# A change to a kernel

A Trainium2 kernel in raw Bass. Each change is traced through the code before it is run; then its result is given, and at the end why.

## The inputs

From the reference program:

~~~python
D_MODEL = 1024
BATCH = 1
SEQ = 256
DEPTH = 2
F32 = jnp.float32
RMS_EPS = 1e-6
NEG = -1e30
N_ATTN_HEADS = 8
ATTN_HEAD_DIM = 64
ATTN_WIDTH = N_ATTN_HEADS * ATTN_HEAD_DIM
REL_BUCKETS = 32
REL_MAX_DIST = 1024
SSD_HEADS = 24
SSD_HEAD_DIM = 64
SSD_INNER = SSD_HEADS * SSD_HEAD_DIM
SSD_GROUPS = 4
SSD_STATE = 128
SSD_CONV = 4
SSD_CHUNK = 128
SSD_XBC = SSD_INNER + 2 * SSD_GROUPS * SSD_STATE
SWA_KV_HEADS = 2
SWA_WINDOW = 128
SWA_BLOCK = 128
GDN_HEADS = 12
GDN_HEAD_DIM = 128
GDN_INNER = GDN_HEADS * GDN_HEAD_DIM
GDN_CONV = 4
GDN_CHUNK = 64
MOBA_BLOCK = 256
MOBA_TOPK = 3
MOBA_QBLOCK = 128
FFN_DIM = 2816
FFN_CONV = 3
MIX_WIDTH = SSD_INNER + ATTN_WIDTH
AB_SIZES = (SSD_INNER, SSD_XBC, SSD_HEADS, ATTN_WIDTH, SWA_KV_HEADS * ATTN_HEAD_DIM, SWA_KV_HEADS * ATTN_HEAD_DIM)
AB_COLS = sum(AB_SIZES)
AB_SPLITS = tuple(int(v) for v in np.cumsum(AB_SIZES)[:-1])
CD_COLS = sum(CD_SIZES)
CD_SPLITS = tuple(int(v) for v in np.cumsum(CD_SIZES)[:-1])
~~~

The reference program's inputs, by name, type and shape:

~~~text
x: float32 [1, 256, 1024]
c: float32 [1, 1024]
rel_bias: float32 [32, 8]
norm_w: float32 [2, 4, 1024]
ada_w: float32 [2, 1024, 6144]
ada_b: float32 [2, 6144]
ab_w_in: float32 [1, 1024, 4888]
ab_w_out: float32 [1, 2048, 1024]
ssd_conv_w: float32 [1, 4, 2560]
ssd_conv_b: float32 [1, 2560]
ssd_dt_bias: float32 [1, 24]
ssd_a_log: float32 [1, 24]
ssd_d: float32 [1, 24]
ssd_norm_w: float32 [1, 1536]
swa_sinks: float32 [1, 8]
cd_w_in: float32 [1, 1024, 7704]
cd_w_out: float32 [1, 2048, 1024]
gdn_conv_w: float32 [1, 4, 4608]
gdn_dt_bias: float32 [1, 12]
gdn_a_log: float32 [1, 12]
gdn_norm_w: float32 [1, 128]
ffn_w_up: float32 [2, 1024, 5632]
ffn_conv_w: float32 [2, 3, 5632]
ffn_conv_b: float32 [2, 5632]
ffn_w_down: float32 [2, 2816, 1024]
~~~

## The kernel

This version passes the check below. Parts that the changes do not touch are left out, as marked.

~~~python
from contextlib import ExitStack
import numpy as np
import concourse.bass as bass
from concourse import mybir
F32 = mybir.dt.float32
F32R = mybir.dt.float32r
ACT = mybir.ActivationFunctionType
ALU = mybir.AluOpType
AX = mybir.AxisListType
ds = bass.ds
P = 128
D_MODEL, SEQ = 1024, 256
DT = D_MODEL // P
NB = SEQ // P
AH, AD = 8, 64
SSD_H, SSD_P, SSD_G = 24, 64, 4
HPG = SSD_H // SSD_G
GH, GD, GC = 12, 128, 64
# ... lines 19 to 21 left out
XBC_T, ZT, GQ_T, MIX_T = 20, 12, 36, 16
# ... lines 23 to 30 left out
PARTS, UNITS = layout()
# ... lines 32 to 39 left out
PRM, PRM_COLS = {}, 0
for _name, _rows in (("c", 8), ("ada_b", 96), ("norm", 64), ("conv0_w", 80), ("conv0_b", 20), ("ssd_norm", 12),
                     ("conv1_w", 144), ("gdn_norm", 1), ("up_w", 264), ("up_b", 88)):
    PRM[_name] = PRM_COLS
    PRM_COLS += _rows
# ... lines 45 to 51 stand in the diff
                  ("ident_chunk", 64), ("pick", 255), ("four", 8), ("mod_four", 4)):
    CST[_name] = CST_COLS
    CST_COLS += _n
CST_FIRST = CST["ones"]
def constants():
    c = np.zeros((P, CST_COLS), np.float32)
    p, f = np.arange(P)[:, None], np.arange(P)[None, :]
    put = lambda name, v: c.__setitem__((slice(None), slice(CST[name], CST[name] + v.shape[1])), v)
    put("ident", np.eye(P))
    put("ident_wrap", np.eye(P)[:, :64])
    put("ones", np.ones((P, P)))
    put("triu", p <= f)
    put("triu_chunk", (p <= f) & (p // GC == f // GC))
    put("same_chunk", p // GC == f // GC)
    put("keep", np.where(f >= p, -NEG, NEG))
# ... lines 67 to 73 stand in the diff
    put("four", p % 32 // 4 == np.arange(8)[None, :])
    put("mod_four", p % 4 == np.arange(4)[None, :])
    put("pick", np.broadcast_to(np.arange(255) == 127, (P, 255)))
    put("eps", np.full((P, 2), EPS_COL))
    return c
# ... lines 79 to 89 left out
def build(nc, w_dram, ada_dram, x_dram, prm_dram, row_dram, cst_dram, bucket_dram, rel_dram, scratch, out_dram):
    with ExitStack() as ctx:
        sem = lambda name: ctx.enter_context(nc.semaphore(name))
        cursor = [-(-nc.sbuf_base // 32) * 32]
        def sb(name, shape, dt=F32, at=None):
            size = int(np.prod(shape[1:])) * 4
            off = cursor[0] if at is None else at
            t = nc.alloc_sbuf_tensor_at(name, [P] + list(shape[1:]), dt, offset=off)
            if at is None:
                cursor[0] += -(-size // 32) * 32
            return t
# ... lines 101 to 104 left out
        KB = 1024
# ... lines 106 to 111 left out
        cst = sb("cst", [P, CST_COLS])
# ... lines 113 to 118 left out
        at_hi, at_lo = region(22 * KB), region(22 * KB)
        a_hi = sb("a_hi", [P, 22, SEQ], F32R, at=at_hi)
        a_lo = sb("a_lo", [P, 22, SEQ], F32R, at=at_lo)
        arena = region(78 * KB)
# ... lines 123 to 133 left out
        conv1 = sb("conv1", [P, GQ_T, SEQ], at=arena)
# ... lines 135 to 175 left out
        y_mix = sb("y_mix", [P, ZT, SEQ], at=arena)
        NS = NB * GH
        v_tok = sb("v_tok", [P, NB, GH, GD], at=arena + 48 * KB)
        k_tok = sb("k_tok", [P, NB, GH, GD], at=arena + 36 * KB)
        attn_t = sb("attn_t", [P, NS, GC], at=arena + 60 * KB)
        state = sb("state", [P, GH, GD], at=arena + 72 * KB)
        dec = sb("dec", [P, NS, GC], at=at_lo + 12 * KB)
        sys_t = sb("sys_t", [P, NS, GC], at=arena + 72 * KB)
# ... lines 184 to 189 stand in the diff
        k_junk = sb("k_junk", [P, 4, GD], at=at_hi)
        resid = sb("resid", [P, 2, 2, 4, GD], at=at_hi)
        v_new = sb("v_new", [P, 2, 3, 4, GD], at=at_lo)
        o_tok = sb("o_tok", [P, NB, GH, GD], at=extra)
        o_sq = sb("o_sq", [P, 3, 4, GD], at=at_hi + 8 * KB)
        o_t = sb("o_t", [P, 3, 4, P], at=arena)
        PB = [ctx.enter_context(nc.psum_tensor(f"proj{i}", [P, 512], F32)) for i in range(4)]
        AB = [ctx.enter_context(nc.psum_tensor(f"acc{i}", [P, 512], F32)) for i in range(4)]
        BANKS = PB + AB
        ada_ps = AB[3]
        def C(name, a=0, n=None, p0=0, p1=P):
            n = n or 128
            return cst[p0:p1, CST[name] + a:CST[name] + a + n]
# ... lines 203 to 206 left out
        in_landed = [sem(f"in_landed{i}") for i in range(6)]
        ada_early = sem("ada_early")
        ada_mids, ada_late = sem("ada_mids"), sem("ada_late")
        bias_vec_stored, hankel_landed, out_stored = sem("bias_vec_stored"), sem("hankel_landed"), sem("out_stored")
        w_landed = [sem(f"w_landed{i}") for i in range(4)]
        ada_landed = [sem(f"ada_landed{i}") for i in range(8)]
        w_rounded, w_split, w_used = sem("w_rounded"), sem("w_split"), sem("w_used")
        ada_rows_mm, ada_copied = sem("ada_rows_mm"), sem("ada_copied")
        ada_terms, ada_added, mods_read = sem("ada_terms"), sem("ada_added"), sem("mods_read")
        act_step, dve_step = sem("act_step"), sem("dve_step")
        prm_turned, prm_ready, c_ready = (sem(n) for n in ("prm_turned", "prm_ready", "c_ready"))
        vec_mm, vec_copied = sem("vec_mm"), sem("vec_copied")
        gain_made, g_spread, g_copied = (sem(n) for n in ("gain_made", "g_spread", "g_copied"))
        y_first, y_sqd, y_part, y_root, y_scaled, x_ready = (
            sem(n) for n in ("y_first", "y_sqd", "y_part", "y_root", "y_scaled", "x_ready"))
        x_sq, x_part, x_root, x_diag, x_turned, h_plain, h_scaled, h_rounded, h_ready = (
            sem(n) for n in ("x_sq", "x_part", "x_root", "x_diag", "x_turned", "h_plain", "h_scaled", "h_rounded", "h_ready"))
        d_high, d_rows = sem("ssd_high"), sem("ssd_rows")
        z_silu = sem("z_silu")
        dt_read, conv_first, conv_taps, conv_done = (sem(n) for n in ("dt_read", "conv_first", "conv_taps", "conv_done"))
        copied = sem("copied")
        dt_copied, dt_turned, v0_copied, v0_turned = (sem(n) for n in ("dt_copied", "dt_turned", "v0_copied", "v0_turned"))
        up_first, up_taps, gelu_done, prod_done, g_rounded, g_ready = (
            sem(n) for n in ("up_first", "up_taps", "gelu_done", "prod_done", "g_rounded", "g_ready"))
        s_scored, s_biased, s_max, s_exp, s_norm = (sem(n) for n in ("s_scored", "s_biased", "s_max", "s_exp", "s_norm"))
        s_turned, s_copied, s_out, s_rounded, s_ready = (
# ... lines 233 to 245 stand in the diff
            sem(n) for n in ("gdn_decay_mm", "gdn_diff", "gdn_decay", "gdn_gram_mm", "gdn_gram"))
        i_off, i_y_mm, i_y, i_z_mm, i_zt_mm, i_inv = (
            sem(n) for n in ("inv_off", "inv_y_mm", "inv_y", "inv_z_mm", "inv_zt_mm", "inv_done"))
        g_scaled = sem("gdn_scaled")
# ... lines 250 to 256 stand in the diff
        freed = {}
        totals = {}
        for name, (n0, cnt) in PARTS.items():
            key = {"dt": (dt_read, 1), "conv": (conv_taps, 3), "up": (up_taps, 2)}.get(name[:-1], (copied, 1))
            if name[:-1] in ("out", "down"):
                continue
            for n in range(n0, n0 + cnt):
                at = totals.get(name[:-1] if key[1] > 1 else str(key[0]), 0) + key[1]
                totals[name[:-1] if key[1] > 1 else str(key[0])] = at
                freed[n] = (key[0], at, key[1])
# ... lines 267 to 273 stand in the diff
        def units(e, name, step):
            cnt = PARTS[name][1]
            for k in range(min(4, cnt)):
                step(k, 0, k)
            span = 8 if name[:-1] == "down" else 4
# ... lines 279 to 302 left out
        def S(name, a=0, n=48, p0=0, p1=P):
            names.setdefault(name, len(names))
            assert len(names) <= 34
            return small[p0:p1, names[name], a:a + n]
        NORM_AT = {"y_ms": 0, "y_part": 4, "y_rms": 6, "y_inv": 8, "x_ms": 10, "x_rms": 12, "x_inv": 14, "root_table": 16, "x_part": 17}
        M = lambda name, a, n: S("norm", NORM_AT[name] + a, n)
        def bc(ap, *shape):
            return ap.broadcast_to(list(shape))
# ... lines 311 to 331 left out
                return not 2 <= k < 14
            count = {"down0": 20}.get(name, 4)
            return k >= count if isinstance(k, int) else count <= 4
        V_BANK = (PB[0], PB[1])
# ... lines 336 to 341 stand in the diff
        block = ctx.enter_context(nc.Block())
        @block.sync
        def _(sp):
            def load_w(n, i=0):
# ... lines 346 to 361 left out
            def stream(n0, end):
                if end - n0 >= 4:
                    with sp.Fori(0, (end - n0) // 4) as i:
                        for j in range(4):
                            load_w(n0 + j, i)
                for n in range(n0 + (end - n0) // 4 * 4, end):
                    load_w(n)
            def hankel_load(v):
                src = bass.AP(tensor=scratch.tensor, offset=v * 384, ap=[[1, P], [768, AH], [1, SEQ]])
                sp.dma_start(biases[v][:, :, :], src).then_inc(hankel_landed, 16)
            sp.dma_start(prm_rows[:, :, :], prm_dram).then_inc(in_landed[0], 16)
            sp.dma_start(cst[:, 0:CST_FIRST], cst_dram[:, 0:CST_FIRST]).then_inc(in_landed[1], 16)
# ... lines 374 to 387 left out
            sp.dma_start(scratch, bias_vec[0:AH, :, :]).then_inc(bias_vec_stored, 16)
            sp.dma_start(rows[:, :], row_dram.broadcast_to([P, ROW_COLS])).then_inc(in_landed[3], 16)
            sp.dma_start(cst[:, CST_FIRST:CST_COLS], cst_dram[:, CST_FIRST:CST_COLS]).then_inc(in_landed[5], 16)
# ... lines 391 to 460 left out
        def _(pe):
            def mm(out, a, b, start=True, stop=True):
                return pe.matmul(out, a, b, start=start, stop=stop, skip_group_check=True)
# ... lines 464 to 496 left out
            def project_first(n, norm):
                both = (n, n + 1) if norm else (n,)
                for u in both:
                    if before[u] is not None:
                        s, at, _ = freed[before[u]]
                        pe.wait_ge(s, at)
                for t in range(8):
# ... lines 504 to 507 left out
                    for u in both:
                        hi, lo, _ = w_half(u, a)
# ... lines 510 to 520 left out
            def turn_dt(layer):
                bank = banks[PARTS[f"dt{layer}"][0]]
# ... lines 523 to 526 left out
            def project(name, some=None, done=0):
                n0 = PARTS[name][0]
                def step(k, i, j):
                    if isinstance(k, int) and k < done:
                        return
                    n = n0 + j
                    if name == "up0" and isinstance(k, int) and k == 3:
                        pe.wait_ge(mods_read, 3)
                    if before[n] is not None:
                        s, at, per = freed[before[n]]
                        pe.wait_ge(s, 4 * per * i + at)
                    for a in range(2):
                        pe.wait_ge(w_split, 8 * i + 2 * n + a + 1)
                        hi, lo, _ = w_half(n, a)
                        for q in range(4):
                            t = 4 * a + q
                            for p_, (u, v) in enumerate(((hi, h_hi), (hi, h_lo), (lo, h_hi))):
                                last = mm(banks[n][:, 0:SEQ], u[:, q], v[:, t], t == 0 and p_ == 0, t == 7 and p_ == 2)
                        last.then_inc(w_used, 1)
                    if name[:-1] == "conv" and isinstance(k, int) and k == 1:
                        turn_dt(int(name[-1]))
                    ada_with(name, k)
                if some is None:
                    units(pe, name, step)
                else:
                    for k in some:
                        step(k, 0, k)
            def project_values(some):
                n0, cnt = PARTS["v1"]
                for k in some:
                    if k == 0:
                        for n in (n0, n0 + 1):
                            s, at, _ = freed[before[n]]
                            pe.wait_ge(s, at)
                    for a in range(2):
                        pe.wait_ge(w_split, 2 * (n0 + k) + a + 1)
                        hi, lo, _ = w_half(n0 + k, a)
# ... lines 564 to 625 left out
                    last = mm(out[:, 0:P], tile[:, b * P:b * P + P], C("pick", P - 1 - col - b), start and b == 0, stop)
# ... lines 627 to 631 left out
            def keep_busy(post, name, count):
                n = PARTS[name][0]
                pe.wait_ge(g_copied, 2 * post + 2)
                s, at, _ = freed[before[n]]
# ... lines 636 to 719 left out
            def ssd():
# ... lines 721 to 725 left out
                for m in range(7):
                    bank = item(m)
                    for q in range(4):
                        t, b = 4 * (m % 3) + q, m // 3
                        src = conv0[:, t, b * P:b * P + P] if m < 6 else conv0[:, 12 + q, 0:P]
# ... lines 731 to 733 left out
                for b in range(NB):
                    bank = item(7 + b)
# ... lines 736 to 754 left out
                def decay_rows(n):
# ... lines 756 to 760 left out
                    pick = bc(four[0:64, h0 // 4 + 2 * b:h0 // 4 + 2 * b + 1], 64, P)
                    mm(AB[n % 2][:, :], pick, cum_rows[0:64, b].rearrange("p a b -> p (a b)")).then_inc(d_decay_mm, 1)
# ... lines 763 to 796 left out
            def stacks(out, a, b, m):
                for q in range(8):
                    for j in range(2):
                        r = row_half(j)
                        last = mm(out[r, q * GC:q * GC + GC], a[r, 8 * m + q], b[r, 8 * m + q] if b is not None else C("ident_chunk", 0, GC, r.start, r.stop))
                return last
            def query_lengths(n):
                pe.wait_ge(q_sqd, n + 1)
# ... lines 805 to 810 left out
                last.then_inc(q_summed, 1)
            def turn_keys(n):
                pe.wait_ge(conv_done, XBC_T + GQ_T)
                if n >= 4:
                    pe.wait_ge(k_copied, n - 3)
                    pe.wait_ge(k_sqd, 4 * n - 12)
# ... lines 817 to 820 left out
            def turn_values(n):
                if n < 4:
                    pe.wait_ge(k_copied, n + 3)
                    pe.wait_ge(k_sqd, 4 * n + 12)
# ... lines 825 to 836 left out
            def decays(n):
# ... lines 838 to 841 left out
                for q in range(4):
                    last = mm(AB[n % 4][:, q * P:q * P + P], bc(S("da", 4 * n + q, 1), P, P), C("triu_chunk"))
                last.then_inc(g_decay_mm, 1)
            def gram(m):
                for w, rhs in ((0, 12), (1, 0)):
                    for q in range(8):
                        b, h = (8 * m + q) // GH, (8 * m + q) % GH
                        for j in range(2):
                            t = slice(b * P + j * GC, b * P + j * GC + GC)
# ... lines 851 to 874 stand in the diff
                pe.wait_ge(g_scaled, 4)
                def states(n):
                    c, g = SCAN[n]
                    if not c:
# ... lines 879 to 889 left out
                def update(n):
# ... lines 891 to 896 left out
                    for q in range(4):
                        for e in range(2):
                            last = mm(BANKS[6 + n % 2][row_half(e), q * GD:q * GD + GD], k_tok[:, c // 2, 4 * g + q, e * GC:e * GC + GC], v_new[:, c % 2, g, q])
                    last.then_inc(c_u_mm, 1)
                def solve_and_read(n, m):
                    if n < len(SCAN):
# ... lines 903 to 909 stand in the diff
                        if n < len(SCAN):
                            h = 4 * g + q
                            rows_ = slice(0, P) if n else row_half(c)
                            last = mm(BANKS[2 + n % 2][row_half(c), q * GD:q * GD + GD], inv_t[rows_, c // 2 * GH + h], resid[rows_, c % 2, n % 2, q])
                            if q == 3:
                                last.then_inc(c_tr_mm, 1)
                        if m >= 0:
                            c_, g_ = SCAN[m]
                            h = 4 * g_ + q
                            last = mm(SCAN_O[m % 3][row_half(c_ + 1), q * GD:q * GD + GD], attn_t[:, c_ // 2 * GH + h],
# ... lines 920 to 922 left out
                pe.wait_ge(copied, last_copy["z1"])
# ... lines 924 to 1023 left out
        def _(act):
            chain = [0]
            def link(ins):
                chain[0] += 1
                ins.then_inc(act_step, 1)
                act.wait_ge(act_step, chain[0])
# ... lines 1030 to 1034 left out
            def round_half(n, a, i=0):
# ... lines 1036 to 1043 left out
                hi, _, src = w_half(n, a)
                act.activation(hi, src, ACT.Copy).then_inc(w_rounded, 1)
            def stream(name, before=None, after=None, some=None):
                n0, cnt = PARTS[name]
                def step(k, i, j):
                    n = n0 + j
                    if name in POSTS:
                        if isinstance(k, int) and k >= cnt - 2:
                            return
                        round_half(n + 2, 0, i)
                        round_half(n + 2, 1, i)
                        if isinstance(k, int) and k == cnt - 3:
                            round_half(n + 3, 0)
                            round_half(n + 3, 1)
                        if isinstance(k, int) and k == (11 if cnt == MIX_T else 17):
                            gain_rows(POSTS.index(name))
                        return
                    round_half(n + 2, 0, i)
                    if n in FIRST:
                        round_half(n + 2, 1)
                    if before is not None:
                        act.wait_ge(w_used, 8 * i + 2 * n + 2)
                        act.nop(nofuse=True)
                        before(k, i, j, banks[n][:, 0:SEQ])
                    if n not in FIRST:
                        round_half(n + 2, 1, i)
                    if after is not None and j:
                        after(k - 1, i, j - 1)
                if some is None:
                    units(act, name, step)
                else:
                    for k in some:
                        step(k, 0, k)
                if after is not None:
                    after(cnt - 1, 0, cnt - 1)
            def conv(layer):
                dst, base = convs[layer], layer * XBC_T
                cnt = (XBC_T, GQ_T)[layer]
                def first(k, i, j, ps):
# ... lines 1083 to 1090 left out
            def up(layer):
                base = 2 * FT * layer
                def first(k, i, j, ps):
# ... lines 1094 to 1170 left out
            def attention(layer):
# ... lines 1172 to 1196 left out
                for h in range(AH):
# ... lines 1198 to 1200 left out
                    act.activation(probs_t[:, h % 4], AB[h % 3][:, 0:384], ACT.Copy).then_inc(s_copied, 1)
# ... lines 1202 to 1212 left out
            def attention_out(layer, t):
                act.wait_ge(s_out, AH * layer + 2 * t + 2)
                act.activation(a_hi[:, 18 + t], O_BANK[t % 2][:, 0:SEQ], ACT.Copy).then_inc(s_rounded, 1)
            def gates(layer):
                n = 48 if layer == 0 else 24
                heads = (SSD_H, GH)[layer]
                act.wait_ge(gate_abs, layer + 1)
                act.activation(S("e", 0, n), S("abs", 0, n), ACT.Exp, scale=-1.0).then_inc(gate_exp, 1)
                act.activation(S("a", 0, heads), rows[:, ROW[f"a_log{layer}"]:ROW[f"a_log{layer}"] + heads], ACT.Exp).then_inc(gate_exp, 1)
# ... lines 1222 to 1224 left out
            def copy_z(k, i, j, ps):
                act.activation(zs[:, k], ps, ACT.Copy).then_inc(copied, 1)
            def z_to_silu(k, i, j, ps):
# ... lines 1228 to 1232 left out
            def ssd():
                flat = lambda ap: ap.rearrange("p a b -> p (a b)")
                def item(m, dst, width=512):
                    act.wait_ge(d_item_mm, m + 1)
                    act.activation(dst, AB[m % 4][:, 0:width], ACT.Copy).then_inc(d_item, 1)
# ... lines 1238 to 1246 left out
                act.activation(cum_t[0:64].rearrange("p a b -> p (a b)"), PB[2][0:64, P:3 * P], ACT.Copy).then_inc(d_high, 1)
# ... lines 1248 to 1282 left out
                for g in range(SSD_G):
                    stream("out0", some=(2 + g,))
                    act.wait_ge(d_mix, g + 1)
                    act.activation(a_hi[:, 3 * g:3 * g + 3], y_mix[:, 3 * g:3 * g + 3], ACT.Copy).then_inc(d_rounded, 1)
            def square(n):
                if n >= 3:
                    act.wait_ge(q_summed, n - 2)
                act.activation(q_sq[:, n % 3], conv1[:, 2 * n:2 * n + 2], ACT.Square).then_inc(q_sqd, 1)
            def key_squares(n):
                act.wait_ge(k_turned, n + 1)
                if n:
                    act.wait_ge(k_sqd, 4 * n)
                for q in range(4):
                    act.activation(k_junk[:, q], AB[n % 4][:, q * P:q * P + P], ACT.Square,
                                   accum_out=S("k_sum", 4 * n + q, 1)).then_inc(k_sqd, 1)
            def key_root():
                act.wait_ge(k_sqd, 24)
                act.activation(S("k_len", 0, 24), S("k_sum", 0, 24), ACT.Sqrt, bias=EPS).then_inc(k_root, 1)
# ... lines 1301 to 1305 left out
            def decays(n):
                flat = lambda ap: ap.rearrange("p a b -> p (a b)")
                act.wait_ge(g_diff, n + 1)
                act.activation(flat(egc[:, 4 * n:4 * n + 4]), AB[n % 4][:, :], ACT.Exp)
                d_ = flat(dec[:, 4 * n:4 * n + 4])
# ... lines 1311 to 1323 stand in the diff
                    if n >= 6:
                        act.wait_ge(o_sqd, 4 * n - 20)
                    for q in range(4):
                        act.activation(o_sq[r, g, q], bank[r, q * GD:q * GD + GD], ACT.Square,
                                       accum_out=S("o_rms", b * GH + 4 * g + q, 1, r.start, r.stop)).then_inc(o_sqd, 1)
                    act.activation(o_tok[r, b, 4 * g:4 * g + 4], bank[r, :].rearrange("p (a d) -> p a d", a=4),
                                   ACT.Copy).then_inc(c_o, 1)
# ... lines 1331 to 1333 left out
                for n, (g, b) in enumerate(OUT_STEPS):
# ... lines 1335 to 1337 left out
                    act.activation(a_hi[:, 4 * g:4 * g + 4, b * P:b * P + P], o_t[:, n % 3], ACT.Copy).then_inc(o_rounded, 1)
# ... lines 1339 to 1343 left out
            def values(k, i, j, ps):
                act.activation(v_rows[:, :], ps, ACT.Copy).then_inc(v0_copied, 1)
            def turned_values():
                act.wait_ge(v0_turned, 1)
                act.activation(att_v[:, :, 0:P], banks[PARTS["v0"][0]][:, SEQ:2 * SEQ].rearrange("p (b c) -> p b c", b=NB),
                               ACT.Copy).then_inc(copied, 1)
            def mixer(layer):
                stream(f"dt{layer}", lambda k, i, j, ps: act.activation(dt_rows[:, :], ps, ACT.Copy).then_inc(dt_copied, 1))
                conv(layer)
                query = lambda k, i, j, ps: act.activation(att_q[:, j], backwards(ps), ACT.Copy, scale=AD ** -0.5).then_inc(copied, 1)
# ... lines 1354 to 1415 left out
        def _(dve):
            chain = [0]
            def link(ins):
                chain[0] += 1
                ins.then_inc(dve_step, 1)
                dve.wait_ge(dve_step, chain[0])
            def fl(ap):
                return ap.rearrange("p a b -> p (a b)")
            def split_half(n, a, i=0):
                if n >= UNITS:
                    return
                hi, lo, src = w_half(n, a)
                dve.wait_ge(w_rounded, 8 * i + 2 * n + a + 1)
                dve.tensor_tensor(lo, src, hi.bitcast(F32), ALU.subtract).then_inc(w_split, 1)
            def ada_term(m, k, i=0):
                p = ada_group(m)
                count = len(ADA_GROUPS[p])
                dst, w, c_ = ada_buffer(p)[:, 0:count], ada_slots(m, count)[0][:, :, k], c_cols[:, k:k + 1]
# ... lines 1434 to 1498 left out
            def read_dt(layer):
                heads = (SSD_H, GH)[layer]
# ... lines 1501 to 1509 left out
            def conv(layer):
                dst, base, cnt = convs[layer], layer * XBC_T, (XBC_T, GQ_T)[layer]
# ... lines 1512 to 1587 left out
            def unit_x(norm, b):
                dve.wait_ge(x_root, 2 * norm + b + 1)
                link(dve.reciprocal(M("x_inv", b, 1), M("x_rms", b, 1)))
                dve.tensor_scalar(diag[:, b], C("ident"), M("x_inv", b, 1), None, ALU.mult).then_inc(x_diag, 1)
            def pre_norm(norm, first_unit):
# ... lines 1593 to 1601 left out
                def rest(k):
# ... lines 1603 to 1607 left out
                    dve.tensor_tensor(h_lo[:, k], yr[:, k], h_hi[:, k].bitcast(F32), ALU.subtract).then_inc(h_ready, 1)
# ... lines 1609 to 1613 left out
            def attention(layer):
                n8 = AH * layer
                heads = lambda ap, half: ap.rearrange("p (a b) -> p a b", a=2)[:, :, 4 * half:4 * half + 4]
                dve.wait_ge(hankel_landed, 16 * (layer + 1))
                for h in range(AH):
                    dve.wait_ge(s_scored, n8 + h + 1)
# ... lines 1620 to 1623 left out
                    if layer and h % 4 == 3:
                        dve.wait_ge(s_biased, 2 * (n8 + h + 1))
                        dve.tensor_scalar(heads(S("neg_max", 0, 16), h // 4), heads(S("max", 0, 16), h // 4), -1.0, None, ALU.mult).then_inc(s_max, 1)
                dve.wait_ge(s_biased, 2 * (n8 + AH))
# ... lines 1628 to 1655 left out
                for t in range(4):
# ... lines 1657 to 1659 left out
                    dve.tensor_tensor(a_lo[:, 18 + t], O_BANK[t % 2][:, 0:SEQ], a_hi[:, 18 + t].bitcast(F32), ALU.subtract).then_inc(s_ready, 1)
                    if layer == 0 and t < 2:
                        stream("z0", some=(2 + t,))
            def gates(layer):
                n, heads = (48, SSD_H) if layer == 0 else (24, GH)
# ... lines 1665 to 1681 left out
                a_ = bc(S("a", 0, heads).rearrange("p (a b) -> p a b", a=1), P, 2, heads)
                dve.scalar_tensor_tensor(two("da"), two("dt"), -1.0, a_, ALU.mult, ALU.mult).then_inc(gate_ready, 1)
            def ssd():
                gates(0)
                dve.wait_ge(in_landed[3], 16)
                dve.wait_ge(in_landed[5], 16)
                for half in range(2):
                    r = slice(half * 64, half * 64 + 64)
                    link(dve.tensor_copy(S("d", 0, 12, half * 64, half * 64 + 64), rows[r, ROW["d"] + half:ROW["d"] + 24:2]))
# ... lines 1691 to 1703 stand in the diff
                low = cum_t[32:64].rearrange("p a b -> p (a b)")
                link(dve.tensor_tensor(low, PB[2][32:64, P:3 * P], low.bitcast(F32), ALU.subtract))
                dve.tensor_copy(four[0:64], C("four", 0, 8, 0, 64))
                for b in range(NB):
                    dve.tensor_tensor(cum_rows[0:64, b], bc(cum_t[0:64, b:b + 1].bitcast(F32), 64, 4, P),
                                      bc(C("mod_four", 0, 4, 0, 64).rearrange("p (a t) -> p a t", t=1), 64, 4, P), ALU.mult).then_inc(d_rows, 1)
# ... lines 1710 to 1772 left out
            def mix_rest(g):
                dve.wait_ge(d_rounded, g + 1)
                for k in range(3 * g, 3 * g + 3):
                    dve.tensor_tensor(a_lo[:, k], y_mix[:, k], a_hi[:, k].bitcast(F32), ALU.subtract).then_inc(mix_ready, 1)
            stack = lambda ap, n: bc(ap.rearrange("p (s d) -> p s d", d=1), ap.shape[0], ap.shape[1], n)
            three = lambda bank: bank[:, :].rearrange("p (a d) -> p a d", a=8)
            def decay_sums():
# ... lines 1780 to 1783 left out
                dve.tensor_tensor(S("tail", 0, 24), PB[2][:, 24:48], S("cum", 0, 24), ALU.subtract).then_inc(g_cum, 1)
            def keys(n):
                dve.wait_ge(g_tail, 1)
                dve.wait_ge(k_sqd, 4 * n + 4)
# ... lines 1788 to 1790 left out
            def scaled_beta():
                dve.wait_ge(k_sqd, 24)
# ... lines 1793 to 1795 left out
            def value_tiles(n):
                dve.wait_ge(k_root, 1)
# ... lines 1798 to 1801 left out
            def decays(n):
                keep = bc(C("keep_chunk", 0, GC).rearrange("p (a d) -> p a d", a=1), P, 4, GC)
                dve.wait_ge(g_decay_mm, n + 1)
                ps = AB[n % 4][:, :].rearrange("p (a d) -> p a d", a=4)
                for j in range(2):
                    r = slice(j * GC, j * GC + GC)
                    last = dve.tensor_tensor(dec[r, 4 * n:4 * n + 4], ps[r, :, r], stack(S("cum", 4 * n, 4, r.start, r.stop), GC), ALU.subtract)
                link(last)
                dve.tensor_tensor(dec[:, 4 * n:4 * n + 4], dec[:, 4 * n:4 * n + 4], keep, ALU.min).then_inc(g_diff, 1)
# ... lines 1811 to 1822 stand in the diff
                link(dve.tensor_tensor(sys_t[:, s8], three(GRAM_BANK[2 * m]), dec[:, s8], ALU.mult))
                link(dve.tensor_tensor(sys_t[:, s8], sys_t[:, s8], stack(S("beta", 8 * m, 8), GC), ALU.mult))
# ... lines 1825 to 1861 stand in the diff
                    if c == 0:
                        if n >= 2:
                            dve.wait_ge(c_tr_mm, n - 1)
                        dve.tensor_copy(resid[r, 0, n % 2], v_tok[r, b, 4 * g:4 * g + 4]).then_inc(c_resid, 1)
                    else:
                        dve.wait_ge(c_ks_mm, n - 2)
                        dve.tensor_tensor(resid[r, c % 2, n % 2], v_tok[r, b, 4 * g:4 * g + 4],
                                          BANKS[0][r, :].rearrange("p (a d) -> p a d", a=4), ALU.subtract).then_inc(c_resid, 1)
                def values(n):
# ... lines 1871 to 1873 left out
                    dve.tensor_tensor(v_new[r, c % 2, g], BANKS[2 + n % 2][r, :].rearrange("p (a d) -> p a d", a=4),
                                      stack(S("beta", b * GH + 4 * g, 4, r.start, r.stop), GD), ALU.mult).then_inc(c_vnew, 1)
                def states(n):
# ... lines 1877 to 1881 left out
                    if c == 0:
                        dve.tensor_copy(state[:, 4 * g:4 * g + 4], BANKS[6 + n % 2][:, :].rearrange("p (a d) -> p a d", a=4)).then_inc(c_state, 1)
                        return
                    for q in range(4):
                        h = 4 * g + q
                        last = dve.scalar_tensor_tensor(state[:, h], state[:, h], S(f"tot{j}", b * GH + h, 1),
# ... lines 1888 to 1894 stand in the diff
                    if n < len(SCAN):
                        residual(n)
                    if n >= 2:
                        states(n - 2)
                def o_rest(n):
                    g, b = OUT_STEPS[n]
                    dve.wait_ge(o_rounded, n + 1)
                    t = slice(b * P, b * P + P)
                    dve.tensor_tensor(a_lo[:, 4 * g:4 * g + 4, t], o_t[:, n % 3], a_hi[:, 4 * g:4 * g + 4, t].bitcast(F32),
                                      ALU.subtract).then_inc(o_split, 1)
# ... lines 1905 to 1907 left out
                def scale(n):
                    g, b = OUT_STEPS[n]
                    o = o_tok[:, b, 4 * g:4 * g + 4]
                    dve.tensor_tensor(o, o, stack(S("o_inv", b * GH + 4 * g, 4), GD), ALU.mult).then_inc(o_scaled, 1)
# ... lines 1912 to 1916 left out
                dve.wait_ge(copied, last_copy["z1"])
# ... lines 1918 to 2003 left out
            pre_norm(2, PARTS["dt1"][0])
            mixer(1)
            post_norm(2)
            pre_norm(3, PARTS["up1"][0])
            up(1)
            stream("down1")
# ... lines 2010 to 2023 stand in the diff
def unit_rows(w):
    return w.reshape(-1, P, D_MODEL).transpose(1, 0, 2)
def unit_wide(w, first):
    return w[:, first:first + 512].reshape(4, 2, P, 512).transpose(2, 0, 1, 3).reshape(P, 4, 8 * P)
def kernel(**inputs):
# ... lines 2029 to 2060 left out
    scratch = nc.dram_tensor("bias_scratch", (AH, 2, 384), F32).ap()
# ... lines 2062 to 2066 left out
~~~

## The check

Each version is built for the chip and then run in the instruction-level simulator with its race detector on. The run must end, and the outputs must be finite and agree with the reference within bounds. A version can fail by a data race, a semaphore race, a deadlock, NaN or inf, wrong values, a read of memory that it has not written, or a refusal by the build. The simulator fills memory that was never written with NaN and refuses most reads of bytes that still belong to an earlier tile.

## Change 1, to the kernel above

~~~diff
--- before.py
+++ after.py
@@ -45,7 +45,8 @@
 PRM_G = -(-PRM_COLS // P)
 ROW = {"dt_bias0": 0, "a_log0": 24, "d": 48, "sinks": 72, "dt_bias1": 80, "a_log1": 92}
 ROW_COLS = 104
-LEVELS = 6
+BASE = 16
+LEVELS = 2
 CST, CST_COLS = {}, 0
 for _name, _n in (("ident", 128), ("ident_wrap", 64), ("eps", 2), ("ones", 128), ("triu", 128), ("triu_chunk", 128), ("same_chunk", 128),
                   ("keep", 128), ("keep_chunk", 64), ("level", LEVELS * 64),
@@ -67,7 +68,7 @@
     s, t = p % GC, np.arange(GC)[None, :]
     put("keep_chunk", np.where(t >= s, -NEG, NEG))
     for lv in range(LEVELS):
-        b = 1 << lv
+        b = BASE << lv
         m = (s // (2 * b) == t // (2 * b)) & (s // b % 2 == 0) & (t // b % 2 == 1)
         c[:, CST["level"] + lv * GC:CST["level"] + (lv + 1) * GC] = m
     put("ident_chunk", s == t)
@@ -184,6 +185,11 @@
         inv = sb("inv", [P, NS, GC], at=at_hi + 12 * KB)
         step_y = sb("step_y", [P, NS, GC], at=at_hi)
         inv_t = sb("inv_t", [P, NS, GC], at=at_lo + 12 * KB)
+        sys_wide = sb("sys_wide", [P, 32, GC], at=arena + 72 * KB)
+        block_inv = sb("block_inv", [P, 2, BASE, BASE], at=at_lo + 8 * KB)
+        block_tmp = sb("block_tmp", [P, 2, BASE, BASE], at=at_lo + 10 * KB)
+        block_rows = sb("block_rows", [P, 2, 4, BASE, BASE], at=at_lo)
+        block_cols = sb("block_cols", [P, 2, 4, BASE, BASE], at=at_hi)
         off = sb("off", [P, NS, GC], at=arena + 66 * KB)
         egc = sb("egc", [P, NS, P], at=extra)
         q_sq = sb("q_sq", [P, 3, 2, SEQ], at=at_hi + 8 * KB)
@@ -233,13 +239,13 @@
             sem(n) for n in ("s_turned", "s_copied", "s_out", "s_rounded", "s_ready"))
         gate_abs, gate_exp, gate_ln, gate_ready = (sem(n) for n in ("gate_abs", "gate_exp", "gate_ln", "gate_ready"))
         d_item_mm, d_item, d_cum_mm, d_cum, d_tail, d_xd = (sem(n) for n in ("ssd_item_mm", "ssd_item", "ssd_cum_mm", "ssd_cum", "ssd_tail", "ssd_xd"))
-        d_stepped = sem("ssd_stepped")
         d_decay_mm, d_diff, d_shifted, d_decay, d_mmat, d_y_mm, d_y = (
             sem(n) for n in ("ssd_decay_mm", "ssd_diff", "ssd_shifted", "ssd_decay", "ssd_mmat", "ssd_y_mm", "ssd_y"))
         d_gated, d_sq, d_sum, d_root, d_inv, d_spread, d_mix, d_rounded, mix_ready = (
             sem(n) for n in ("ssd_gated", "ssd_sq", "ssd_sum", "ssd_root", "ssd_inv", "ssd_spread", "ssd_mix", "ssd_rounded", "mix_ready"))
-        q_sqd, q_summed, q_read, k_sqd, k_root, k_scaled = (
-            sem(n) for n in ("q_sqd", "q_summed", "q_read", "k_sqd", "k_root", "k_scaled"))
+        q_sqd, q_summed, q_read, k_sqd, k_root = (
+            sem(n) for n in ("q_sqd", "q_summed", "q_read", "k_sqd", "k_root"))
+        b_mm, b_solved, b_moved = sem("block_mm"), sem("block_solved"), sem("block_moved")
         v_turned, v_copied, k_turned, k_copied = (sem(n) for n in ("v_turned", "v_copied", "k_turned", "k_copied"))
         g_cum_mm, g_cum, g_tail, g_tot = (sem(n) for n in ("gdn_cum_mm", "gdn_cum", "gdn_tail", "gdn_total"))
         g_decay_mm, g_diff, g_decay, g_gram_mm, g_gram = (
@@ -250,7 +256,7 @@
         c_ks_mm, c_resid, c_tr_mm, c_vnew, c_o_mm, c_o, c_u_mm, c_state = (
             sem(n) for n in ("scan_ks_mm", "scan_resid", "scan_tr_mm", "scan_vnew", "scan_o_mm", "scan_o", "scan_u_mm", "scan_state"))
         o_ms = sem("o_ms")
-        zeroed, resid_zeroed = sem("zeroed"), sem("resid_zeroed")
+        zeroed = sem("zeroed")
         o_sqd, o_root, o_scaled, o_turned, o_mixed, o_rounded = (
             sem(n) for n in ("o_sqd", "o_root", "o_scaled", "o_turned", "o_mixed", "o_rounded"))
         o_split = sem("o_split")
@@ -267,7 +273,7 @@
         def bank_id(n):
             name = next(q for q, (n0, cnt) in PARTS.items() if n0 <= n < n0 + cnt)
             if name == "z1":
-                return 6 if n >= PARTS["z1"][0] + 4 else 1
+                return 6 + n % 2 if n >= PARTS["z1"][0] + 4 else 1
             return n % 4 if name[:-1] in ("dt", "conv", "up") else n % 2
         banks = {n: BANKS[bank_id(n)] for n in freed}
         before = {n: max((m for m in freed if m < n and bank_id(m) == bank_id(n)), default=None) for n in freed}
@@ -336,6 +342,8 @@
         OUT_STEPS = [(g, b) for g in range(GH // 4) for b in range(NB)]
         GRAM_BANK = (AB[0], AB[1], AB[3], PB[3], PB[0], PB[3])
         SCAN_O = (PB[1], AB[0], AB[1])
+        BLOCK_BANKS = [BANKS[i] for i in (1, 2, 3, 4, 5, 0, 1, 2)]
+        Z_WITH = {(0, 0): 9, (0, 2): 10, (1, 0): 11}
         row_half = lambda c: slice(c % 2 * GC, c % 2 * GC + GC)
         DIFF_ON_DVE = (2, 5, 8, 11)
         SCAN = [(c, g) for c in range(SEQ // GC) for g in range(GH // 4)]
@@ -851,24 +859,48 @@
                             last = mm(GRAM_BANK[2 * m + w][j * GC:j * GC + GC, q * GC:q * GC + GC], conv1[:, 12 + h, t],
                                       conv1[:, rhs + h, t])
                     last.then_inc(g_gram_mm, 1)
+            def take_blocks():
+                for c in range(BASE):
+                    for q in range(4):
+                        eye = C("ident").rearrange("p (j r) -> p j r", j=2)[:, :, BASE * q:BASE * q + BASE]
+                        last = mm(BANKS[0][32 * q:32 * q + 32, 32 * c:32 * c + 32], sys_wide[:, :, BASE * q + c], eye)
+                last.then_inc(b_mm, 1)
+            def return_blocks():
+                pe.wait_ge(b_moved, 4)
+                rows_ = block_rows.rearrange("p j q r c -> p (j q r) c")
+                cols_ = block_cols.rearrange("p j q c r -> p (j q c) r")
+                for u, bank in enumerate(BLOCK_BANKS):
+                    if u == 4:
+                        pe.wait_ge(b_solved, 5)
+                    if u >= 6:
+                        pe.wait_ge(b_moved, u - 1)
+                    for i in range(4):
+                        k = 4 * (u % 4) + i
+                        src = (rows_ if u < 4 else cols_)[:, :, k]
+                        last = pe.transpose(bank[:, i * P:i * P + P], src, C("ident"))
+                    last.then_inc(b_mm, 1)
             def gdn():
                 pe.wait_ge(g_gram, 6)
+                take_blocks()
+                for k in range(4, 8):
+                    project("z1", some=(k,))
+                s_, at, _ = freed[PARTS["z1"][0] + 3]
+                pe.wait_ge(s_, at)
+                return_blocks()
+                project("z1", some=(8,))
                 for lv in range(LEVELS):
                     for m in range(3):
+                        pe.wait_ge(i_off, 3 * lv + m + 1)
                         if lv:
-                            pe.wait_ge(i_off, 3 * lv + m + 1)
-                            pe.wait_ge(i_inv, 3 * (lv - 1) + m + 1)
+                            pe.wait_ge(i_inv, m + 1)
                         else:
-                            pe.wait_ge(i_off, m + 1)
-                        stacks(BANKS[m], off, inv if lv else None, m).then_inc(i_y_mm, 1)
-                    if not lv:
-                        continue
+                            pe.wait_ge(b_moved, 12)
+                        stacks(BANKS[m], off, inv, m).then_inc(i_y_mm, 1)
                     for m in range(3):
-                        at = 3 * (lv - 1) + m + 1
-                        if at + 4 <= ZT:
-                            project("z1", some=(at + 3,))
-                        pe.wait_ge(i_y, at)
-                        if lv < LEVELS - 1:
+                        if (lv, m) in Z_WITH:
+                            project("z1", some=(Z_WITH[lv, m],))
+                        pe.wait_ge(i_y, 3 * lv + m + 1)
+                        if not lv:
                             stacks(BANKS[3 + m], inv_t, step_y, m).then_inc(i_z_mm, 1)
                         stacks(BANKS[m], step_y, inv_t, m).then_inc(i_zt_mm, 1)
                 pe.wait_ge(i_inv, 3 * LEVELS)
@@ -903,7 +935,7 @@
                         c, g = SCAN[n]
                         pe.wait_ge(c_resid, n + 1)
                         if n == 1:
-                            pe.wait_ge(resid_zeroed, 2)
+                            pe.wait_ge(zeroed, 8)
                         if n >= 2:
                             pe.wait_ge(c_vnew, n - 1)
                     for q in range(4):
@@ -1311,13 +1343,28 @@
                 act.activation(d_, d_, ACT.Exp).then_inc(g_decay, 1)
             def gdn():
                 flat = lambda ap: ap.rearrange("p a b -> p (a b)")
-                for lv in range(1, LEVELS):
+                for k in (4, 5, 6):
+                    stream("z1", z_to_silu, some=(k,))
+                act.wait_ge(zeroed, 1)
+                act.wait_ge(b_solved, 1)
+                for q in range(4):
+                    r = slice(32 * q, 32 * q + 32)
+                    act.activation(block_rows[r, :, q], block_inv[r], ACT.Copy).then_inc(b_moved, 1)
+                stream("z1", z_to_silu, some=(7,))
+                for u, bank in enumerate(BLOCK_BANKS):
+                    act.wait_ge(b_mm, u + 2)
+                    dst = (inv if u < 4 else inv_t).rearrange("p n (q c) -> p c q n", c=BASE)[:, 4 * (u % 4):4 * (u % 4) + 4]
+                    src = bank[:, :].rearrange("p (c q n) -> p c q n", c=4, q=4)[:, :, :, 0:NS]
+                    act.activation(dst, src, ACT.Copy).then_inc(b_moved, 1)
+                stream("z1", z_to_silu, some=(8,))
+                for lv in range(LEVELS):
                     for m in range(3):
                         s8 = slice(8 * m, 8 * m + 8)
                         act.wait_ge(i_y_mm, 3 * lv + m + 1)
                         act.activation(flat(step_y[:, s8]), BANKS[m][:, :], ACT.Copy).then_inc(i_y, 1)
-                        if 3 * (lv - 1) + m + 4 < ZT:
-                            stream("z1", z_to_silu, some=(3 * (lv - 1) + m + 4,))
+                    for m in range(3):
+                        if (lv, m) in Z_WITH:
+                            stream("z1", z_to_silu, some=(Z_WITH[lv, m],))
                 for n, (c, g) in enumerate(SCAN):
                     b, r, bank = c // 2, row_half(c + 1), SCAN_O[n % 3]
                     act.wait_ge(c_o_mm, n + 1)
@@ -1691,13 +1738,12 @@
                 for b in range(NB):
                     heads = xs_tok[:, b].rearrange("p (h d) -> p h d", h=24)
                     dve.wait_ge(d_item, 3 * b + 3)
-                    dve.tensor_tensor(heads, heads, bc(S("dt", 24 * b, 24).rearrange("p (h d) -> p h d", d=1), P, 24, 64),
-                                      ALU.mult).then_inc(d_stepped, 1)
+                    link(dve.tensor_tensor(heads, heads, bc(S("dt", 24 * b, 24).rearrange("p (h d) -> p h d", d=1), P, 24, 64),
+                                      ALU.mult))
                 dve.wait_ge(d_cum_mm, 1)
                 link(dve.tensor_copy(S("cum", 0, 48), PB[2][:, 0:48]))
                 dve.tensor_tensor(S("tail", 0, 24), PB[2][:, 48:72], S("cum", 0, 24), ALU.subtract).then_inc(d_cum, 1)
                 dve.wait_ge(d_tail, 1)
-                dve.wait_ge(d_stepped, 1)
                 dve.tensor_tensor(xd[:, :].rearrange("p (h d) -> p h d", h=24), xs_tok[:, 0].rearrange("p (h d) -> p h d", h=24),
                                   bc(S("tail", 0, 24).rearrange("p (h d) -> p h d", d=1), P, 24, 64), ALU.mult).then_inc(d_xd, 1)
                 dve.wait_ge(d_high, 1)
@@ -1811,12 +1857,27 @@
             def query_lengths():
                 dve.wait_ge(q_summed, 6)
                 dve.tensor_scalar(S("o_eps", 0, 24), PB[3][:, 96:120], EPS_COL, EPS_COL * GD, ALU.add, ALU.mult).then_inc(q_read, 1)
-            def off_blocks(lv, m):
-                s8 = slice(8 * m, 8 * m + 8)
-                mask = bc(C("level", lv * GC, GC).rearrange("p (a d) -> p a d", a=1), P, 8, GC)
-                dve.tensor_tensor(off[:, s8], sys_t[:, s8], mask, ALU.mult).then_inc(i_off, 1)
+            def invert_blocks():
+                m_ = BANKS[0][:, :].rearrange("p (r j c) -> p j r c", r=BASE, j=2)
+                dve.wait_ge(b_mm, 1)
+                dve.wait_ge(zeroed, 5)
+                for k in range(BASE - 1):
+                    below, cols = slice(k + 1, BASE), slice(0, k + 1)
+                    shape = (P, 2, BASE - 1 - k, k + 1)
+                    tmp = block_tmp[:, :, below, cols]
+                    link(dve.tensor_tensor(tmp, bc(m_[:, :, below, k:k + 1], *shape), bc(block_inv[:, :, k:k + 1, cols], *shape), ALU.mult))
+                    last = dve.tensor_tensor(block_inv[:, :, below, cols], block_inv[:, :, below, cols], tmp, ALU.subtract)
+                    if k == BASE - 2:
+                        last.then_inc(b_solved, 1)
+                    else:
+                        link(last)
+                    if k in (6, 10):
+                        stream("z1", some=(4 + (k > 6),))
+                dve.wait_ge(b_solved, 1)
+                for q in range(4):
+                    r = slice(32 * q, 32 * q + 32)
+                    dve.tensor_copy(block_cols[r, :, q], block_inv[r].rearrange("p j r c -> p j c r")).then_inc(b_solved, 1)
             def systems(m):
-                ident = bc(C("ident_chunk", 0, GC).rearrange("p (a d) -> p a d", a=1), P, 8, GC)
                 s8 = slice(8 * m, 8 * m + 8)
                 dve.wait_ge(g_gram_mm, 2 * m + 1)
                 dve.wait_ge(g_decay, min(6, 2 * m + 2))
@@ -1825,37 +1886,23 @@
                 dve.sem_inc(g_gram, 1)
                 dve.wait_ge(g_gram_mm, 2 * m + 2)
                 dve.tensor_tensor(attn_t[:, s8], three(GRAM_BANK[2 * m + 1]), dec[:, s8], ALU.mult).then_inc(g_gram, 1)
-                off_blocks(0, m)
-                dve.wait_ge(i_off, m + 1)
-                dve.tensor_tensor(inv_t[:, s8], ident, off[:, s8], ALU.subtract)
             def gdn():
-                ident = bc(C("ident_chunk", 0, GC).rearrange("p (a d) -> p a d", a=1), P, 8, GC)
-                def scale_chunks(first, b):
-                    t = conv1[:, first:first + GH, b * P:b * P + P]
-                    dve.tensor_tensor(t, t, egc[:, b * GH:b * GH + GH], ALU.mult).then_inc(g_scaled, 1)
+                invert_blocks()
+                for k in (6, 7, 8):
+                    stream("z1", some=(k,))
+                dve.wait_ge(b_moved, 12)
                 for lv in range(LEVELS):
-                    if lv == 0:
-                        for m in range(3):
-                            s8 = slice(8 * m, 8 * m + 8)
-                            dve.wait_ge(i_y_mm, m + 1)
-                            dve.tensor_tensor(inv[:, s8], ident, three(BANKS[m]), ALU.subtract).then_inc(i_inv, 1)
-                    if lv < LEVELS - 1:
-                        for m in range(3):
-                            dve.wait_ge(i_y_mm, 3 * lv + m + 1)
-                            off_blocks(lv + 1, m)
-                    if lv:
-                        for m in range(3):
-                            s8 = slice(8 * m, 8 * m + 8)
-                            dve.wait_ge(i_inv, 3 * (lv - 1) + m + 1)
-                            if lv < LEVELS - 1:
-                                dve.wait_ge(i_z_mm, 3 * (lv - 1) + m + 1)
-                                dve.tensor_tensor(inv[:, s8], inv[:, s8], three(BANKS[3 + m]), ALU.subtract)
-                            dve.wait_ge(i_zt_mm, 3 * (lv - 1) + m + 1)
-                            dve.tensor_tensor(inv_t[:, s8], inv_t[:, s8], three(BANKS[m]), ALU.subtract).then_inc(i_inv, 1)
-                            if 3 * (lv - 1) + m + 4 < ZT:
-                                stream("z1", some=(3 * (lv - 1) + m + 4,))
-                        if lv < LEVELS - 1:
-                            scale_chunks(12 * (lv % 2), (lv - 1) // 2)
+                    for m in range(3):
+                        s8 = slice(8 * m, 8 * m + 8)
+                        if lv:
+                            dve.wait_ge(i_inv, m + 1)
+                        else:
+                            dve.wait_ge(i_z_mm, m + 1)
+                            dve.tensor_tensor(inv[:, s8], inv[:, s8], three(BANKS[3 + m]), ALU.subtract)
+                        dve.wait_ge(i_zt_mm, 3 * lv + m + 1)
+                        dve.tensor_tensor(inv_t[:, s8], inv_t[:, s8], three(BANKS[m]), ALU.subtract).then_inc(i_inv, 1)
+                        if (lv, m) in Z_WITH:
+                            stream("z1", some=(Z_WITH[lv, m],))
                 def residual(n):
                     c, g = SCAN[n]
                     b, r = c // 2, slice((c % 2) * GC, (c % 2) * GC + GC)
@@ -1888,7 +1935,7 @@
                                                         BANKS[6 + n % 2][:, q * GD:q * GD + GD], ALU.mult, ALU.add)
                     last.then_inc(c_state, 1)
                 dve.wait_ge(g_tot, 2)
-                dve.wait_ge(zeroed, 1)
+                dve.wait_ge(zeroed, 6)
                 for n in range(len(SCAN) + 2):
                     if n >= 2:
                         values(n - 2)
@@ -2010,14 +2057,38 @@
             post_norm(3)
         @block.gpsimd
         def _(pool):
+            def off_blocks(lv, m):
+                s8 = slice(8 * m, 8 * m + 8)
+                mask = C("level", lv * GC, GC).rearrange("p (a d) -> p a d", a=1).broadcast_to([P, 8, GC])
+                pool.tensor_tensor(off[:, s8], sys_t[:, s8], mask, ALU.mult).then_inc(i_off, 1)
+            pool.wait_ge(s_scored, 2 * AH)
+            pool.memset(block_rows[:, :, :, :, :], 0.0).then_inc(zeroed, 1)
+            for m in range(2):
+                pool.wait_ge(g_gram, 2 * m + 1)
+                off_blocks(0, m)
+            pool.wait_ge(s_turned, 2 * AH)
+            pool.memset(block_cols[:, :, :, :, :], 0.0).then_inc(zeroed, 1)
+            pool.wait_ge(s_out, 2 * AH)
+            flat = block_inv.rearrange("p j r c -> p j (r c)")
+            pool.memset(flat[:, :, :], 0.0).then_inc(zeroed, 1)
+            pool.wait_ge(zeroed, 3)
+            for j in range(2):
+                pool.memset(flat[:, j, 0:BASE * BASE:BASE + 1], 1.0).then_inc(zeroed, 1)
+            pool.wait_ge(g_gram, 5)
+            off_blocks(0, 2)
+            pool.wait_ge(g_gram_mm, 6)
+            for first, b in ((12, 0), (0, 0), (12, 1), (0, 1)):
+                t = conv1[:, first:first + GH, b * P:b * P + P]
+                pool.tensor_tensor(t, t, egc[:, b * GH:b * GH + GH], ALU.mult).then_inc(g_scaled, 1)
             pool.wait_ge(s_ready, 8)
+            pool.wait_ge(b_mm, 9)
             pool.memset(v_new[:, :, :, :, :], 0.0).then_inc(zeroed, 1)
-            pool.wait_ge(i_zt_mm, 3 * (LEVELS - 1))
-            pool.wait_ge(zeroed, 1)
+            for m in range(3):
+                pool.wait_ge(i_y_mm, m + 1)
+                off_blocks(1, m)
+            pool.wait_ge(i_zt_mm, 3 * LEVELS)
             for j in range(2):
-                if j:
-                    pool.wait_ge(resid_zeroed, 1)
-                pool.memset(resid[row_half(1 - j), j], 0.0).then_inc(resid_zeroed, 1)
+                pool.memset(resid[row_half(1 - j), j], 0.0).then_inc(zeroed, 1)
 def unit_columns(w, first, count, width=P):
     v = w[:, first:first + count * width].reshape(8, P, count, width)
     return v.transpose(1, 2, 0, 3).reshape(P, count, 8 * P)
~~~

### Trace

1. The hunks in order.
   - Constants: `BASE = 16`, `LEVELS` 6→2, `level` masks use `BASE << lv`.
   - Buffers: `sys_wide` (arena+72K, 8 KiB), `block_inv`, `block_tmp`, `block_rows` (at_lo), `block_cols` (at_hi).
   - Semaphores: `d_stepped`, `k_scaled`, `resid_zeroed` go; `b_mm`, `b_solved`, `b_moved` come.
   - `bank_id`: late z1 units use banks 6 and 7. `BLOCK_BANKS` and `Z_WITH` are new.
   - PE: `take_blocks`, `return_blocks`, two merge levels; scan waits `zeroed` 8.
   - ACT: copies to `block_rows`, `inv`, `inv_t`; z1 units 4 to 11 rescheduled.
   - DVE: ssd uses `link`; `invert_blocks`; shorter merge; scan waits `zeroed` 6.
   - Pool: `off_blocks`, conv1 scaling, five early memsets, `v_new`, `resid`.

2. Masks. b = 16 and 32 merge 16→32→64, so two levels follow 16-wide inverses. `CST_COLS` follows from `LEVELS`. Pool reads the masks after `g_gram` 1, which DVE raises after `dve.wait_ge(in_landed[5], 16)` in ssd.

3. `take_blocks` indexing. `eye` is 1 where p = 64j+16q+r, so bank 0 gets at partition 32q+n, column 32c+16j+r, the value sys[64j+16q+r, n, 16q+c]. DVE views the columns as `(r j c)`, so row is the system's column t and column is s: a lower triangle. Each matmul starts a group in its own columns; `first_mm` clears bits, not data (the Trainium skill's PSUM page), and nothing accumulates.

4. Does `sys_wide` read foreign bytes? It has 32 slots of 256 bytes, arena+72K to arena+80K; `sys_t` fills 6 KiB and the arena is 78 KiB. Slots 24..31 are the 2 KiB after the arena. The lines that place `extra` are left out. If `extra` follows, they are `egc` slots 0..3, written by ACT before `g_decay`, which DVE awaits before `g_gram` 6. A junk slot reaches only output partitions 32q+24..31, so it does not mix there.

5. Could junk partitions hurt later? The transposes read all partitions, the junk ones too. With `egc`, each value is an exponential of a cumulative decay and is equal in every partition; the 15 elimination steps on such columns stay finite. `[:, :, :, 0:NS]` drops them. This rests on the left-out neighbour.

6. `invert_blocks` by hand. k=0: below 1..15, cols 0..0; tmp = M[below,0]·X[0,0]; X[below,0] -= tmp. k=7: below 8..15, cols 0..7. k=14: row 15, cols 0..14. Every step is linked or ends in `b_solved` 1, then waited. The product's operands are one PSUM and one SBUF input, with three free dimensions. X starts as identity: `zeroed` 3 gates the diagonal memsets, whose elements 0, 17, ..., 255 are the diagonal, and DVE waits `zeroed` 5. Right.

7. `return_blocks`. Column k of `(j q r) c` transposes to partition 64j+16q+r, free 32q'+n, nonzero for q' = q only because the rest was memset. ACT writes `inv[t, n, 16q'+c]`; the `(j q c) r` view gives `inv_t[s, n, 16q'+r]`. For u=0, c is 0..3; for u=3, 12..15; for u=7, `inv_t` 12..15. The orientation agrees with the old `inv_t = ident - off`.

8. Bank reuse there. Bank 1 held z1 unit 3: closed by `freed[PARTS["z1"][0] + 3]`. Bank 0 at u=5: DVE's last read precedes `b_solved` 1, and PE waited for 5. Banks 1 and 2 again at u=6, 7: `b_moved` 5 and 6 are 4 row copies plus u=0 and u=1. Level 0 waits for 12, which is 4+8.

9. Banks 6 and 7. The first units on them find no earlier user in `freed`; AB[2], AB[3] carried, among others, decays and gram, these read before `g_gram` 6, which PE has awaited. At the end, ACT drains unit 11 after the last `i_y`, so no later `i_y` covers it. Is `update(1)` into `BANKS[7]` unordered? `pe.wait_ge(copied, last_copy["z1"])` stands at function level after the helper definitions, ahead of the scan's issue loop. That closes it.

10. Unit schedule for deadlock. Project 6 needs split 6 from DVE's stream 4 at k=6, which needs ACT's stream 4 rounding, before any wait on unit 6. Project 7 likewise from k=10. ACT waits `b_solved` after streams 4..6, all served without it. Project 8 needs DVE stream 6, issued after `b_solved` 5. DVE stream 8 needs ACT stream 8, after eight bank copies that depend only on PE. Projects 9, 10 use splits from DVE streams 7, 8; project 11 uses stream 9 at (0,0), whose ACT half follows three `i_y`. No cycle.

11. Merge. lv0 y waits `i_off` m+1 and `b_moved` 12; zt overwrites `BANKS[m]` after `i_y`; `inv` changes after `i_z_mm`, `inv_t` after `i_zt_mm`; lv1 y waits `i_inv` m+1. Pool refills `off[m]` only after `i_y_mm` m+1, and lv1 awaits `i_off` 3+m+1. Pool's level-1 read of `sys_t` precedes the scan's `state` in the same bytes through that chain.

12. Pool and overlays. `g_gram` 1, 3, 5 follow linked writes of `sys_t` groups 0, 1, 2. conv1 scaling waits `g_gram_mm` 6, so the grams have read it; `egc` is ready through `g_decay` 6. `v_new` (12 KiB at at_lo) covers `block_rows`, `block_inv`, `block_tmp`: `b_mm` 9 = 1+8 transposes means all are used. `inv_t` lies over `dec`, last read before `g_gram` 6. `block_cols` lies over `k_junk`, written by ACT before the decays that `g_gram` 3 depends on. The attention buffers under at_hi and at_lo are in left-out lines; the waits on `s_scored`, `s_turned`, `s_out` at 16 cover that layer's PE reads.

13. `zeroed` values. 1 is `block_rows`, 5 the diagonals, 6 `v_new`, 8 both `resid` halves. The sixth cannot precede the fifth: it follows `b_mm` 9, which needs DVE past `zeroed` 5. The two `resid` memsets no longer wait between them, but touch disjoint rows and planes, and PE waits for the total. DVE's residual for c=0 writes the other half.

14. Removed names. `link` completes both `xs_tok` products before later use, stronger than `d_stepped` 1. Whether a left-out line still names `d_stepped` or `k_scaled` cannot be seen; no printed line does.

15. Weighing: no printed line yields a fault. The riskiest new access is the 2 KiB tail of `sys_wide`, closed if `egc` lies after the arena, since `g_decay` then orders it, and by `0:NS` dropping its results; next the attention overlays. The forecast is a pass.

Verdict before the run: it passes the check (chance of passing: 77 in 100).

### Result

The version read memory that it had not written, or went out of bounds.

~~~text
RuntimeError: Attempt to read data for sbuf tensor sys_wide_126 (id: 83) accessed memory that's potentially conflicting with
  - sys_t_122 (line 98, 
~~~

## Trying a fix

The message refuses a read through `sys_wide_126` (id 83): its bytes still belong to `sys_t_122`, placed by `sb`'s allocation at line 98; the text is cut there. Both begin at `arena + 72 * KB`; `systems` writes only `sys_t`, nothing writes `sys_wide`, and `take_blocks` reads the latter. Step 4 asked about the bytes but overlooked this ownership.

`sys_t` has 24 slots of 256 bytes; `sys_wide` adds eight, likely `egc`'s, so widening the name would not help. The repair reads 24 slots through `sys_t`. Partitions 32q+24 to 32q+31 of bank 0 then keep old gram values, which elimination could make non-finite before the transposes. DVE therefore zeroes the bank first, as the seventh `g_gram`, which PE awaits. Other printed new overlays are written under the name that reads them.

~~~diff
--- before.py
+++ after.py
@@ -186,5 +186,4 @@
         step_y = sb("step_y", [P, NS, GC], at=at_hi)
         inv_t = sb("inv_t", [P, NS, GC], at=at_lo + 12 * KB)
-        sys_wide = sb("sys_wide", [P, 32, GC], at=arena + 72 * KB)
         block_inv = sb("block_inv", [P, 2, BASE, BASE], at=at_lo + 8 * KB)
         block_tmp = sb("block_tmp", [P, 2, BASE, BASE], at=at_lo + 10 * KB)
@@ -864,5 +863,5 @@
                     for q in range(4):
                         eye = C("ident").rearrange("p (j r) -> p j r", j=2)[:, :, BASE * q:BASE * q + BASE]
-                        last = mm(BANKS[0][32 * q:32 * q + 32, 32 * c:32 * c + 32], sys_wide[:, :, BASE * q + c], eye)
+                        last = mm(BANKS[0][32 * q:32 * q + NS, 32 * c:32 * c + 32], sys_t[:, :, BASE * q + c], eye)
                 last.then_inc(b_mm, 1)
             def return_blocks():
@@ -881,5 +880,5 @@
                     last.then_inc(b_mm, 1)
             def gdn():
-                pe.wait_ge(g_gram, 6)
+                pe.wait_ge(g_gram, 7)
                 take_blocks()
                 for k in range(4, 8):
@@ -1860,4 +1859,5 @@
             def invert_blocks():
                 m_ = BANKS[0][:, :].rearrange("p (r j c) -> p j r c", r=BASE, j=2)
+                dve.memset(BANKS[0][:, :], 0.0).then_inc(g_gram, 1)
                 dve.wait_ge(b_mm, 1)
                 dve.wait_ge(zeroed, 5)
~~~

Every slot is now read under the name that wrote it. The zeroed partitions leave `block_inv` at identity there, and `0:NS` drops them. The memset follows DVE's linked read of the gram bank; PE waits for 7, raised before DVE waits for `b_mm`, so no cycle shows. Matmuls with 24 output partitions at starts 0, 32, 64 and 96 are new. The larger risk is a second fault in the hidden attention overlays. A pass is more likely than not. Chance of passing: 70 in 100.

The patched version passed the check.

The run confirms that reading `sys_t` under its own name closes the refused read, and that 24-partition outputs at the four starts build and pass. The patched version was not run on a chip. For slots 0 to 23 it reads the same bytes after the same writes, so there the new name only satisfies the check; beyond that, the tail is no longer read at all. In return `take_blocks` waits for one added DVE memset. Whether that memset and the seventh `g_gram` are needed no run tested alone.

## Why change 1 failed

The rule is the check's own: most reads of bytes that still belong to an earlier tile are refused, this matmul's here among them, whatever order the semaphores give. Before the change DVE wrote and read the system as `sys_t`, and PE read only `off`, `inv` and their like under their own names.

For slots 0 to 23 only the checker objects: `g_gram` orders them. On a chip the tail's effect is unclear; its owner is not printed.

The trace in hindsight. Step 4 tested only slots 24 to 31. It took slots 0 to 23 as safe because "`sys_t` fills 6 KiB", that is, because the bytes were written, without asking under which name. The diff shows the answer: `sys_wide` appears once as an allocation and once as a matmul operand, never as a destination. Step 4 also let a supposed neighbour, `egc`, excuse the tail, and step 15 leaned on that and on `0:NS`, which drops results but does not make the read allowed. Its "no printed line yields a fault" is false: the refused read is the printed matmul in `take_blocks`. The patched version reads no tail and gives the spare partitions defined zeros.

Step 6 says the operands have "three free dimensions"; `m_[:, :, below, k:k + 1]` broadcast to `(P, 2, BASE - 1 - k, k + 1)` does have three, so that stands. Step 13's "PE waits for the total" matches `pe.wait_ge(zeroed, 8)`: 1+1+1+2+1+2 = 8.

To carry over. When a change allocates a second tensor name over an existing one's bytes, look for a write under the new name before its first read; under this simulator, bytes written through the old name do not count for most reads.
